# A change to a kernel

A Trainium2 kernel in raw Bass. Each change is traced through the code before it is run; then its result is given, and at the end why.

## The inputs

From the reference program:

~~~python
D_MODEL = 1024
BATCH = 1
SEQ = 1024
DEPTH = 2
PLE_DIM = 256
N_HEADS_DIFF = 4
DIFF_HEAD_DIM = 128
DIFF_HALF = DIFF_HEAD_DIM // 2
N_HEADS_FOX = 4
FOX_HEAD_DIM = 128
DIFF_W = N_HEADS_DIFF * DIFF_HEAD_DIM
FOX_W = N_HEADS_FOX * FOX_HEAD_DIM
MIX_W_EVEN = DIFF_W + FOX_W
EVEN_IN = 3 * DIFF_W + 3 * FOX_W + N_HEADS_FOX
Q_BLOCK = 128
GLA_HEADS = 4
GLA_DK = (D_MODEL // 2) // GLA_HEADS
GLA_DV = D_MODEL // GLA_HEADS
GLA_LOWRANK = 16
GLA_GATE_NORM = 16.0
GLA_CHUNK = 64
MIX_W_ODD = GLA_HEADS * GLA_DV
ODD_IN = 2 * GLA_HEADS * GLA_DK + 2 * GLA_HEADS * GLA_DV + GLA_LOWRANK
D_FF = 4 * D_MODEL
EPS = 1e-6
N_EVEN = (DEPTH + 1) // 2
N_ODD = DEPTH // 2
kernel_name = "hybrid_diff_fox_gla_trunk"
_drawn_inputs = setup_inputs
def setup_inputs(seed: int = 0) -> dict:
    key = jax.random.key(seed)
    ks = jax.random.split(key, 32)
    def nrm(k, shape, scale):
        return jax.random.normal(k, shape, jnp.float32) * scale
    def gain(k, shape):
        return 1.0 + 0.02 * jax.random.normal(k, shape, jnp.float32)
    return {
        "x": nrm(ks[0], (BATCH, SEQ, D_MODEL), 1.0),
        "p": nrm(ks[1], (DEPTH, BATCH, SEQ, PLE_DIM), 1.0),
        "norm_mix": gain(ks[2], (DEPTH, D_MODEL)),
        "norm_mlp": gain(ks[3], (DEPTH, D_MODEL)),
        "norm_ple": gain(ks[4], (DEPTH, D_MODEL)),
        "norm_final": gain(ks[5], (D_MODEL,)),
        "even_w_in": nrm(ks[6], (N_EVEN, D_MODEL, EVEN_IN), D_MODEL ** -0.5),
        "even_b_f": jax.random.uniform(ks[7], (N_EVEN, N_HEADS_FOX), jnp.float32, 1.0, 4.0),
        "lam_q1": nrm(ks[8], (N_EVEN, DIFF_HALF), 0.1),
        "lam_k1": nrm(ks[9], (N_EVEN, DIFF_HALF), 0.1),
        "lam_q2": nrm(ks[10], (N_EVEN, DIFF_HALF), 0.1),
        "lam_k2": nrm(ks[11], (N_EVEN, DIFF_HALF), 0.1),
        "diff_subln": gain(ks[12], (N_EVEN, DIFF_HEAD_DIM)),
        "even_w_o": nrm(ks[13], (N_EVEN, MIX_W_EVEN, D_MODEL), MIX_W_EVEN ** -0.5),
        "odd_w_in": nrm(ks[14], (N_ODD, D_MODEL, ODD_IN), D_MODEL ** -0.5),
        "odd_w_gk": nrm(ks[15], (N_ODD, GLA_LOWRANK, GLA_HEADS * GLA_DK), GLA_LOWRANK ** -0.5),
        "odd_b_gk": nrm(ks[16], (N_ODD, GLA_HEADS * GLA_DK), 0.1),
        "gla_onorm": gain(ks[17], (N_ODD, GLA_DV)),
        "odd_w_o": nrm(ks[18], (N_ODD, MIX_W_ODD, D_MODEL), MIX_W_ODD ** -0.5),
        "w_up": nrm(ks[19], (DEPTH, D_MODEL, D_FF), D_MODEL ** -0.5),
        "w_down": nrm(ks[20], (DEPTH, D_FF, D_MODEL), D_FF ** -0.5),
        "w_ple_gate": nrm(ks[21], (DEPTH, D_MODEL, D_MODEL), D_MODEL ** -0.5),
        "w_ple_proj": nrm(ks[22], (DEPTH, PLE_DIM, D_MODEL), PLE_DIM ** -0.5),
    }
def setup_inputs(seed=0):
    import zlib
    import numpy as np
    out = dict(_drawn_inputs(seed))
    spreads = {}
    factors = {'norm_ple': 49.634,
     'norm_final': 7.282,
     'lam_k1': 8.0,
     'lam_q2': 8.0,
     'diff_subln': 5.114,
     'odd_b_gk': 3.101,
     'gla_onorm': 30.901,
     'norm_mlp': 2.786}
    for name, (base, spread) in spreads.items():
        noise = np.random.default_rng([zlib.crc32(name.encode()), seed]).standard_normal(out[name].shape)
        drawn = base * np.exp(spread * noise) if base else spread * noise
        out[name] = __import__('jax').numpy.asarray(drawn.astype(out[name].dtype))
    for name, factor in factors.items():
        out[name] = (out[name] * factor).astype(out[name].dtype)
    return out
~~~

## The kernel

This version passes the check below. Parts that the changes do not touch are left out, as marked.

~~~python
from contextlib import ExitStack
import concourse.bass as bass
from concourse import mybir
from concourse.alu_op_type import AluOpType as ALU
F32 = mybir.dt.float32
F32R = mybir.dt.float32r
I32 = mybir.dt.int32
ACT = mybir.ActivationFunctionType
AX = mybir.AxisListType.X
ds = bass.ds
P = 128
D = 1024
SEQ = 1024
KT = D // P
HALF = SEQ // 2
NQT = SEQ // P
# ... lines 17 to 26 left out
HEADS = 8
DIFF_HEADS = 4
FIRST_PRODUCTS = 26
GLA_HEADS = 4
DK = 128
DV = 256
LOWRANK = 16
LEVELS = 7
EPS = 1e-6
# ... lines 36 to 42 stand in the diff
O_ORDER = [0, 1, 2, 4, 5, 6, 3, 7]
PANELS_MIX = 1 + 3 * HEADS
# ... lines 45 to 47 left out
GROUPS_LATE = [(0, HALF), (HALF, HALF // 2), (HALF + HALF // 2, HALF // 2)]
# ... lines 49 to 91 left out
    def at(self, add=0):
        v = self.c + add
        for k, r in self.terms:
            v = r * k + v
        return v
    def cols(self, n, scale=None, add=0):
        s = self.times(n if scale is None else scale)
        return ds(s.at(add), n)
class Chain:
    def __init__(self, eng, sem):
        self.eng, self.sem, self.base, self.n = eng, sem, Idx(0), 0
    def link(self, ins):
        self.n += 1
        ins.then_inc(self.sem, 1)
        self.eng.wait_ge(self.sem, self.base.at(self.n))
    def enter(self, reg, steps, start=0):
# ... lines 108 to 126 left out
PLAN = [plan_layer(0), plan_layer(1)]
# ... lines 128 to 141 left out
RAMP = {(15, 2): [(0, 0)], (15, 3): [(0, 1), (0, 2)], (15, 4): [(0, 3), (1, 0)], (15, 5): [(0, 4), (0, 5), (1, 1)],
# ... lines 143 to 146 left out
def taken_in(n, j):
    found = list(RAMP.get((n, j), []))
# ... lines 149 to 186 left out
def build_trunk(nc, x_t, p_t, panels, folds, gains, b_f, lam_vec, g_sub, w_gk, b_gk, g_on, out_t):
# ... lines 188 to 191 left out
    ctx = ExitStack()
    with ctx:
# ... lines 194 to 202 left out
        def sb(name, shape, dt=F32):
            return ctx.enter_context(nc.sbuf_tensor(name, shape, dt))
        def sem(name):
            return ctx.enter_context(nc.semaphore(name))
# ... lines 207 to 231 left out
        v_t, c_row, q_raw, k_raw, lmask_built = m["v_t"], m["c_row"], m["q_raw"], m["k_raw"], m["lmask_built"]
        p_hi = [b_lo[:, KT - 1].rearrange("p (k n) -> p k n", k=2), a_hi[:, 4].rearrange("p (k n) -> p k n", k=2)]
        o_raw1, dec, lev, att = m["o_raw1"], m["dec"], m["lev"], m["att"]
        q_dec, k_dec, k_tok, gl_t, resets = m["q_dec"], m["k_dec"], m["k_tok"], m["gl_t"], m["resets"]
        m = overlay(
            [("h", [P, KT, SEQ], F32)],
            [("q_hi", [P, SEQ], F32R), ("q_lo", [P, SEQ], F32R), ("k_hi", [P, SEQ], F32R),
             ("k_lo", [P, SEQ], F32R), ("v_hi", [P, NQT, P], F32R), ("v_lo", [P, NQT, P], F32R),
             ("prob", [P, 2, SEQ], F32)],
            [("q_t", [P, SEQ], F32), ("k_t", [P, SEQ], F32), ("vg_t", [P, 2, SEQ], F32),
# ... lines 242 to 247 stand in the diff
        whi = sb("whi", [P, 2, KT, P], F32R)
        wlo = sb("wlo", [P, 2, KT, P], F32R)
        rstd = sb("rstd", [P, SEQ])
        m = overlay([("sumsq", [P, 2, HALF], F32)],
                    [("q2_rest", [P, SEQ], F32R)])
        sumsq, q2_rest = m["sumsq"], m["q2_rest"]
        m = overlay([("zt", [P, 2, HALF], F32), ("zs", [P, 2, HALF], F32)],
                    [("cm", [P, SEQ], F32R), ("q1_rest", [P, SEQ], F32R)])
# ... lines 256 to 273 stand in the diff
        GSUB, BF, BGK, GON = 10, 11, 12, 16
        LAM1, LAM2 = 18, 19
        NEG, L, RL = 20, 24, 28
        C2 = 32
        SEL = 36
# ... lines 279 to 281 left out
        gemm_ps = ctx.enter_context(nc.psum_tensor("gemm_ps", [P, 2, HALF], F32))
        s_ps = ctx.enter_context(nc.psum_tensor("s_ps", [P, 2, SEQ], F32))
# ... lines 284 to 300 left out
        gains_loaded, const_loaded, const_ready = sem("gains_loaded"), sem("const_loaded"), sem("const_ready")
        gp_const, lam_exp, ph_ready = sem("gp_const"), sem("lam_exp"), sem("ph_ready")
# ... lines 303 to 306 left out
        scores_ready, negmax_ready, exp_ready, w_ready = (sem("scores_ready"), sem("negmax_ready"),
# ... lines 308 to 311 left out
        pv_ready, o_evacuated = sem("pv_ready"), sem("o_evacuated")
        sub_sq, sub_sum, sub_ms, sub_root, sub_done = (sem("sub_sq"), sem("sub_sum"), sem("sub_ms"),
# ... lines 314 to 319 stand in the diff
        raw_scaled = sem("raw_scaled")
        sig_ready, h_ready, o_gated = sem("sig_ready"), sem("h_ready"), sem("o_gated")
# ... lines 322 to 424 left out
            return {"T1": (b11, b12, b11), "T3": (b12, b12, b22), "T2": (b11, b22, b11), "T4": (b21, b21, b11)}[name]
# ... lines 426 to 431 stand in the diff
            return a_hi[:, k]
        def late_lo(k):
            return a_hi[:, LATE + k]
        def late_bank(n):
            return s_ps[:, n // 2, n % 2 * HALF:n % 2 * HALF + GROUPS_LATE[n][1]]
        def group_cols(t, n):
            return t.rearrange("p h n -> p (h n)")[:, GROUPS_LATE[n][0]:sum(GROUPS_LATE[n])]
        def half_cols(half):
            return slice(half * HALF, (half + 1) * HALF)
# ... lines 441 to 443 left out
        def _(sp):
# ... lines 445 to 456 left out
            for layer, st in enumerate(PLAN):
# ... lines 458 to 465 left out
                def wo_and_residual(o, first):
                    if first and layer == 1:
                        sp.wait_ge(gla_o, GLA_HEADS * NQT)
# ... lines 469 to 472 left out
                    if first and layer == 0:
                        sp.wait_ge(scores_ready, task(Idx(HEADS - 1), NQT - 1, 0, False).at(1))
# ... lines 475 to 484 left out
                if layer == 0:
                    sp.wait_ge(o_evacuated, 4 * HEADS + 1)
# ... lines 487 to 603 left out
        def _(pe):
            def product(out, hi_w, lo_w, hi_x, lo_x, start, stop):
                nc.tensor.matmul(out, hi_w, hi_x, start=start, stop=False, skip_group_check=True)
                nc.tensor.matmul(out, hi_w, lo_x, start=False, stop=False, skip_group_check=True)
                return nc.tensor.matmul(out, lo_w, hi_x, start=False, stop=stop, skip_group_check=True)
# ... lines 609 to 636 left out
            def filler(share, first):
                done = [0]
                def fill(point):
# ... lines 640 to 654 left out
            def attention(hd, diff, share):
                maps = 2 if diff else 1
                if share is NO_SHARE:
                    def fill(point):
# ... lines 659 to 661 left out
                else:
                    fill = filler(share, hd.times(3) + (PLAN[0]["heads"] + 3))
                def scores(i, mp):
                    keys = (i + 1) * P
                    bank_pair = mp if diff else i % 2
                    qs = slice(i * P, (i + 1) * P)
                    for c0 in range(0, keys, HALF):
                        c1 = min(keys, c0 + HALF)
                        out = s_ps[:, bank_pair, c0:c1]
                        if not diff and c0 and i >= 2 and GROUPS[i - 2] == 2:
                            pe.wait_ge(tr_lo, hd.times(GROUPS_HEAD).at(sum(GROUPS[:i - 1])))
                        if diff:
# ... lines 674 to 687 stand in the diff
                        if g == 1:
                            between()
# ... lines 690 to 695 left out
                        row = prob[:, 1, row_place(i, (i + 1) * P)] if diff else prob[:, i % 2]
# ... lines 697 to 700 left out
                def values(c):
                    groups = sum(GROUPS[:2 * c + 2])
                    pe.wait_ge(tr_lo, hd.times(GROUPS_HEAD).at(groups - GROUPS[2 * c + 1] + 1))
                    pe.wait_ge(o_evacuated, hd.times(4).at(c + 1))
                    for j in range(2 * c + 2):
                        if j == 4:
                            pe.wait_ge(tr_lo, hd.times(GROUPS_HEAD).at(groups))
                        q0 = P if j == 2 * c + 1 else 0
# ... lines 709 to 716 stand in the diff
                        pe.wait_ge(q_second_ready, hd.times(2).at(mp + 1))
                    scores(0, mp)
                first_row(0)
                fill(0)
                pe.wait_ge(unit_free, hd.times(6).at(8))
                pe.wait_ge(o_evacuated, hd.times(4).at(1))
                for t in range(NQT):
                    last = nc.tensor.transpose(to_ps[:, t * P:(t + 1) * P], v_t[:, t * P:(t + 1) * P], ident[:])
# ... lines 725 to 727 left out
                fill(1)
                for i in range(NQT):
                    for mp in range(2):
                        if i + 1 < NQT and mp < maps:
                            if diff:
                                pe.wait_ge(exp_ready, task(hd, i, mp, diff).at(1))
                            elif i >= 1:
# ... lines 735 to 740 stand in the diff
                        values(i // 2 - 1)
                    if not diff and i == 1:
                        pe.wait_ge(sub_sq, hd.at(1 - SUB_LAG))
                        for half in range(2):
# ... lines 745 to 757 stand in the diff
                fill = filler(share, first)
                pe.wait_ge(unit_free, v_panel.times(2).at(2))
                if share.units != 8:
                    pe.wait_ge(on_ms, hd.at())
                for t in range(2):
                    for c in range(NQT):
                        last = nc.tensor.transpose(s_ps[:, t, c * P:(c + 1) * P], vg_t[:, t, c * P:(c + 1) * P], ident[:])
                last.then_inc(vtok_sum, 1)
                fill(0)
# ... lines 767 to 952 left out
            def late_sums(n):
# ... lines 954 to 956 left out
                ins = nc.tensor.matmul(out, ones[:], group_cols(sumsq[:], n), start=True, stop=not last,
                                       skip_group_check=True)
                if last:
                    pe.wait_ge(sq_ready, LATE_SQUARES + LATE_UNITS)
                    ins = nc.tensor.matmul(out, ones[:], zs[:, (LATE_UNITS - 1) % 2, 0:size], start=False, stop=True,
                                           skip_group_check=True)
                ins.then_inc(norm_sum, 1)
            for k in range(LATE_UNITS):
                _, c, size = late_tile(k)
# ... lines 966 to 976 left out
        def _(gp):
            steps = Chain(gp, g_step)
            gp.dma_start(gcol[:], gains).then_inc(gains_loaded, 16)
            gp.dma_start(colc[:, GSUB:GSUB + 1], g_sub).then_inc(const_loaded, 16)
# ... lines 981 to 987 stand in the diff
                                               base=0, pattern=[[-1, P]], channel_multiplier=1))
            steps.link(nc.gpsimd.memset(colc[:, SEL:SEL + DIFF_HEADS], 0.0))
            for row in (0, LOW_ROW):
# ... lines 991 to 998 stand in the diff
                gp.wait_ge(sq_ready, a.at(1))
                return a
            def tile_squares(n, o, first):
                for half in range(2):
                    a = add_squares(n, o, half)
                    if first:
                        if n >= 1:
                            gp.wait_ge(norm_sum, 2 * n)
                        nc.gpsimd.tensor_copy(sumsq[:, half], zs[:, half]).then_inc(sq_added, 1)
# ... lines 1008 to 1153 left out
        def _(act):
# ... lines 1155 to 1157 left out
            def w_hi(p):
# ... lines 1159 to 1163 left out
                A(whi[:, p.parity], wraw[:, p.parity], ACT.Copy).then_inc(w_hi_ready, 1)
            def finish(n, o, half, next_hi):
# ... lines 1166 to 1169 left out
                if next_hi is not None:
                    A(next_hi[:, o.cols(1), half_cols(half)].rearrange("p a n -> p (a n)"), src, ACT.Copy,
                      scale=gcol[:, o.cols(1, add=KT * n)]).then_inc(x_hi_ready, 1)
                A(zs[:, half], src, ACT.Square).then_inc(sq_ready, 1)
            def ln_exp_tables():
                nc.scalar.preload_act_table_set("natural_log_exp_and_others")
            def norm_root_of(n, src=s_ps[:, 0]):
                for half in range(2):
                    act.wait_ge(norm_sum, 2 * n + half + 1)
                    r = rstd[:, half_cols(half)]
                    A(r, src[:, half_cols(half)], ACT.Ln, scale=1.0 / D, bias=eps).then_inc(norm_ms, 1)
                    act.wait_ge(norm_ms, 2 * n + half + 1)
                    A(r, r, ACT.Exp, scale=-0.5).then_inc(norm_root, 1)
# ... lines 1183 to 1193 left out
            def split_q(mp):
                own = map_rows(mp)
                A(q_twice[mp][own], q_raw[own], ACT.Copy).then_inc(qk_hi_ready, 1)
            def second_q(mp):
                own, other = map_rows(mp), map_rows(1 - mp)
                A(q_twice[mp][other], q_raw[own], ACT.Copy).then_inc(q_second_ready, 1)
            def split_qk(hd, diff):
                if not diff:
                    act.wait_ge(unit_free, hd.times(6).at(6))
                    A(q_hi[:], q_raw[:], ACT.Copy).then_inc(qk_hi_ready, 1)
                    A(k_hi[:], k_raw[:], ACT.Copy).then_inc(qk_hi_ready, 1)
# ... lines 1205 to 1209 left out
            def split_gates(hd):
                A(cm[0:GATE_ROWS], c_row[0:GATE_ROWS], ACT.Copy,
                  scale=colc[0:GATE_ROWS, hd.cols(1, add=SEL - DIFF_HEADS)]).then_inc(cm_hi_ready, 1)
            def split_o(src, o, halves=(0, 1)):
                for half in halves:
                    A(a_hi[:, o.cols(1), half_cols(half)].rearrange("p a n -> p (a n)"),
                      src[:, o.cols(1), half_cols(half)].rearrange("p a n -> p (a n)"),
                      ACT.Copy).then_inc(x_hi_ready, 1)
            def attention(hd, diff, share, following, next_diff):
# ... lines 1219 to 1224 left out
                def exps(i, mp):
                    n = (i + 1) * P
# ... lines 1227 to 1233 stand in the diff
                act.wait_ge(vt_ready, hd.at(1))
                A(v_hi[:].rearrange("p a n -> p (a n)"), to_ps[:], ACT.Copy).then_inc(v_hi_ready, 1)
                if not diff:
                    A(v_t[:], o_raw[:, hd.cols(1, scale=1, add=-SUB_LAG)].rearrange("p a n -> p (a n)"),
# ... lines 1238 to 1241 left out
                for i in range(NQT):
# ... lines 1243 to 1245 left out
                    if diff:
                        n, c = (i + 1) * P, RL + 2 * (i % 2)
                        act.wait_ge(coef_ready, hd.times(2 * NQT).at(2 * i + 1))
                        row = prob[:, 0, row_place(i, n)]
                        A(row, row, ACT.Copy, scale=colc[:, c:c + 1]).then_inc(scaled_ready, 1)
# ... lines 1251 to 1263 left out
                    for g in range(GROUPS[i]):
                        n = min(4, i + 1 - 4 * g)
                        act.wait_ge(tr_ready, hd.times(GROUPS_HEAD).at(done + 1))
                        A(pt_hi[:, 4 * g:4 * g + n, (i % 2) * P:(i % 2 + 1) * P],
                          turned(i, g, diff)[:, 0:n * P].rearrange("p (j q) -> p j q", q=P),
                          ACT.Copy).then_inc(tr_hi, 1)
                        done += 1
                        if ahead and g == 0:
# ... lines 1272 to 1277 stand in the diff
                            last = A(v_t[:, half_cols(half)], s_ps[:, half, HALF:SEQ], ACT.Ln, scale=1.0 / P, bias=eps)
                        last.then_inc(sub_ms, 1)
                        act.wait_ge(sub_ms, hd.at(1 - SUB_LAG))
                        A(v_t[:], v_t[:], ACT.Exp, scale=-0.5).then_inc(sub_root, 1)
                    take(4 * i + 5)
                    if ahead:
                        split_k(hd + 1, 1)
                        split_q(1)
# ... lines 1286 to 1293 stand in the diff
                        split_o(o_raw, Idx(O_ORDER[i]))
                take(len(share.counts))
                if last_head:
                    act.wait_ge(o_evacuated, 4 * HEADS + 1)
                    split_o(o_raw, Idx(O_ORDER[KT - 1]))
            def log_sigmoid_part(x, t):
                steps.link(A(t, x, ACT.Abs))
                steps.link(A(t, t, ACT.Exp, scale=-1.0))
                return A(t, t, ACT.Ln, bias=colc[0:x.shape[0], ONE:ONE + 1])
# ... lines 1303 to 1305 left out
            def output_gate(p, halves=(0, 1), tables=True):
                for half in halves:
                    act.wait_ge(unit_free, p.times(2).at(half + 1))
                    A(zs[:, half], zt[:, half], ACT.Sigmoid).then_inc(sig_ready, 1)
                if tables:
                    ln_exp_tables()
            def gla_head(hd, share, first, following):
# ... lines 1313 to 1322 left out
                for e in range(LEVELS + 2):
                    act.wait_ge(dec_in, hd.times(LEVELS + 2).at(e + 1))
                    if e > LEVELS:
                        A(lev[:], lev[:], ACT.Exp).then_inc(dec_exp, 1)
                    elif e == LEVELS:
                        A(dec[:], b_cum[:], ACT.Exp)
                        A(colc[:, EB:EB + NQT], b_cum[:, P - 1:SEQ:P], ACT.Exp).then_inc(dec_exp, 1)
                    else:
                        A(dec[:], dec[:], ACT.Exp).then_inc(dec_exp, 1)
# ... lines 1332 to 1334 left out
                A(k_tok[:], to_ps[:], ACT.Copy).then_inc(ktok_ready, 1)
# ... lines 1336 to 1349 left out
                A(dec[:], s_ps[:, 0], ACT.Ln, scale=1.0 / DV, bias=eps).then_inc(on_ms, 1)
                act.wait_ge(on_ms, hd.at(1))
                A(dec[:], dec[:], ACT.Exp, scale=-0.5).then_inc(on_root, 1)
# ... lines 1353 to 1357 left out
            def rest_of_layer(layer):
# ... lines 1359 to 1453 left out
                def next_hi(o, half):
# ... lines 1455 to 1462 left out
                    A(b_hi[:, o, half_cols(half)], piece(o, half), ACT.Copy,
                      scale=g(st["norm"] + 2, o)).then_inc(x_hi_ready, 1)
# ... lines 1465 to 1591 left out
            def late_w_hi(k):
# ... lines 1593 to 1595 left out
                A(late_hi(k), wraw[:, n % 2].rearrange("p k m -> p (k m)"), ACT.Copy).then_inc(w_hi_ready, 1)
            def late_gates():
                def gate(k):
# ... lines 1599 to 1601 left out
                    A(zs[:, k % 2, 0:size], zt[:, k % 2, 0:size], ACT.Sigmoid).then_inc(sig_ready, 1)
                def square(k):
                    o, c, size = late_tile(k)
                    act.wait_ge(h_ready, 16 + 2 * (KT - LATE) + k + 1)
                    A(zs[:, k % 2, 0:size], h[:, o, c:c + size], ACT.Square).then_inc(sq_ready, 1)
                def root(n):
# ... lines 1608 to 1611 left out
                    A(r, late_bank(n), ACT.Ln, scale=1.0 / D, bias=eps).then_inc(norm_ms, 1)
                    act.wait_ge(norm_ms, 2 * 6 + n + 1)
                    A(r, r, ACT.Exp, scale=-0.5).then_inc(norm_root, 1)
# ... lines 1615 to 1633 left out
            def first_hi(o, half):
                act.wait_ge(x_first if (o, half) == (0, 0) else x_loaded[o], 16)
                A(a_hi[:, o, half_cols(half)], h[:, o, half_cols(half)], ACT.Copy,
                  scale=gcol[:, o:o + 1]).then_inc(x_hi_ready, 1)
# ... lines 1638 to 1644 left out
                    square_first(o - 1, half)
                    first_hi(o, half)
# ... lines 1647 to 1656 stand in the diff
            A(colc[:, LAM1:LAM1 + 2], colc[:, LAM1:LAM1 + 2], ACT.Exp).then_inc(lam_exp, 1)
            w_hi(Idx(3))
            act.wait_ge(fl_ready, 1)
            log_sigmoid_part(prob[0:GATE_ROWS, 0], prob[0:GATE_ROWS, 1]).then_inc(fl_log, 1)
# ... lines 1661 to 1697 left out
        def _(dve):
            steps = Chain(dve, v_step)
            V = nc.vector
            def w_lo(p):
# ... lines 1702 to 1704 left out
                if isinstance(p.at(), int) and p.at() == PLAN[1]["mix"]:
                    raw, split = (t[:, p.parity].rearrange("p k (g c) -> p k g c", c=2 * LOWRANK)[:, :, :, LOWRANK:]
                                  for t in (wraw, whi))
                    V.tensor_tensor(split, raw, split, ALU.subtract).then_inc(w_lo_ready, 1)
                    return
                V.tensor_tensor(wlo[:, p.parity], wraw[:, p.parity], whi[:, p.parity],
                                ALU.subtract).then_inc(w_lo_ready, 1)
            def tile_of(t, o, half):
                return t[:, o.cols(1), half_cols(half)].rearrange("p a n -> p (a n)")
            def split_lo(n, o, half, x, hi, lo):
                dve.wait_ge(x_hi_ready, x.at(1))
                V.scalar_tensor_tensor(tile_of(lo, o, half), tile_of(h, o, half), gcol[:, o.cols(1, add=KT * n)],
                                       tile_of(hi, o, half), ALU.mult, ALU.subtract).then_inc(x_lo_ready, 1)
# ... lines 1718 to 1738 left out
            def q_rest_of(mp):
                own = map_rows(mp)
                V.tensor_tensor(q_rest[mp][own], q_raw[own], q_twice[mp][own],
                                ALU.subtract).then_inc(qk_lo_ready, 1)
            def split_qk(hd, diff):
# ... lines 1744 to 1748 left out
                for n, (raw, hi, lo) in enumerate(((q_raw, q_hi, q_lo), (k_raw, k_hi, k_lo))):
                    dve.wait_ge(qk_hi_ready, hd.times(2).at(n + 1))
                    V.tensor_tensor(lo[:], raw[:], hi[:], ALU.subtract).then_inc(qk_lo_ready, 1)
            def split_gates(hd):
                dve.wait_ge(cm_hi_ready, hd.at(1 - DIFF_HEADS))
                low = slice(LOW_ROW, GATE_ROWS)
                V.scalar_tensor_tensor(cm[low], c_row[low], colc[low, hd.cols(1, add=SEL - DIFF_HEADS)],
                                       cm[low], ALU.mult, ALU.subtract).then_inc(cm_lo_ready, 1)
            def split_o(src, x, o, halves=(0, 1)):
                for n, half in enumerate(halves):
                    dve.wait_ge(x_hi_ready, x.at(n + 1))
                    V.tensor_tensor(tile_of(a_lo, o, half), tile_of(src, o, half), tile_of(a_hi, o, half),
                                    ALU.subtract).then_inc(x_lo_ready, 1)
# ... lines 1762 to 1768 left out
            def attention(hd, diff, share, following, next_diff):
# ... lines 1770 to 1773 left out
                ahead = following and next_diff
                def negmax(i, mp):
# ... lines 1776 to 1783 stand in the diff
                                  to_ps[:, HALF:HALF + 256]).then_inc(o_evacuated, 1)
                for mp in range(maps):
                    negmax(0, mp)
                dve.wait_ge(v_hi_ready, hd.at(1))
                V.tensor_tensor(v_lo[:].rearrange("p a n -> p (a n)"), to_ps[:], v_hi[:].rearrange("p a n -> p (a n)"),
                                ALU.subtract).then_inc(v_lo_ready, 1)
# ... lines 1790 to 1810 left out
                for i in range(NQT):
# ... lines 1812 to 1814 left out
                    if last_head and i:
                        if O_ORDER[i - 1] == DIFF_HEADS - 1:
                            dve.wait_ge(sub_done, DIFF_HEADS)
                        split_o(o_raw, Idx(x_o + 2 * (i - 1)), Idx(O_ORDER[i - 1]))
                    if diff:
# ... lines 1820 to 1822 left out
                        V.scalar_tensor_tensor(prob[:, 1, at], prob[:, 1, at], colc[:, C2 + c + 1:C2 + c + 2],
                                               prob[:, 0, at], ALU.mult, ALU.add).then_inc(w_ready, 1)
# ... lines 1825 to 1833 left out
                    for g in range(GROUPS[i]):
# ... lines 1835 to 1837 left out
                        q = slice((i % 2) * P, (i % 2 + 1) * P)
                        V.tensor_tensor(pt_lo[:, 4 * g:4 * g + n, q],
                                        turned(i, g, diff)[:, 0:n * P].rearrange("p (j q) -> p j q", q=P),
# ... lines 1841 to 1853 stand in the diff
                        V.scalar_tensor_tensor(o, o, colc[:, GSUB:GSUB + 1], v_t[:], ALU.mult,
# ... lines 1855 to 1866 left out
                if last_head:
                    dve.wait_ge(o_evacuated, 4 * HEADS + 1)
# ... lines 1869 to 1892 left out
            def evacuate_gate(hd, p, u):
                t, half = u // 2, u % 2
                dve.wait_ge(unit_ready, p.times(2).at(half + 1))
                V.tensor_tensor(zt[:, half], bank(half), rstd[:, half_cols(half)], ALU.mult).then_inc(unit_free, 1)
# ... lines 1897 to 1904 left out
            def keep_gate(p, u):
                half = u % 2
                dve.wait_ge(unit_ready, p.times(2).at(half + 1))
                V.tensor_tensor(zt[:, half], bank(half), rstd[:, half_cols(half)], ALU.mult).then_inc(unit_free, 1)
                if half:
                    for hf in range(2):
                        dve.wait_ge(sig_ready, SIG_MIX1 + 4 * (GLA_HEADS - 1) + hf + 1)
# ... lines 1912 to 2039 left out
            def rest_of_layer(layer):
# ... lines 2041 to 2084 left out
                        V.scalar_tensor_tensor(C11, b["A"], 0.0, rstd[:, half_cols(0)], ALU.max,
                                               ALU.mult).then_inc(fold_read, 1)
# ... lines 2087 to 2116 left out
                        V.tensor_tensor(u2, b["A"], u2, ALU.add).then_inc(fold_read, 1)
# ... lines 2118 to 2127 left out
                        V.tensor_tensor(out, b["A" if j == 2 else "E" if j == 6 else "D"], out, ALU.add).then_inc(fold_read, 1)
# ... lines 2129 to 2324 left out
                    return
                w_lo(Idx(st["tail"] + 8))
# ... lines 2327 to 2334 stand in the diff
            w_lo(Idx(0))
            total = sumsq[:].rearrange("p h n -> p (h n)")
# ... lines 2337 to 2342 left out
            for o in range(KT):
# ... lines 2344 to 2346 left out
                    w_lo(Idx(1))
                if o >= 2:
# ... lines 2349 to 2354 stand in the diff
            V.tensor_reduce(colc[:, LAM1:LAM1 + 2], k_raw[:, 256:384].rearrange("p (t n) -> p t n", t=2), AX,
                            ALU.add).then_inc(const_ready, 1)
            w_lo(Idx(2))
            dve.wait_ge(ph_ready, 1)
            V.memset(q1_rest[64:128].bitcast(F32), 0.0)
            V.memset(cm[:].bitcast(F32), 0.0)
            norm_scale(0)
            V.memset(q2_rest[0:64].bitcast(F32), 0.0)
# ... lines 2363 to 2370 left out
            V.tensor_scalar(prob[0:F, 0], prob[0:F, 0], colc[0:F, BF:BF + 1], None, ALU.add).then_inc(fl_ready, 1)
# ... lines 2372 to 2377 left out
            for u in range(2, 4):
                evacuate_raw(Idx(0), u, s_ps[:, 1, half_cols(u % 2)])
            dve.wait_ge(fl_log, 1)
            log_sigmoid(prob[0:F, 0], prob[0:F, 1], 1.0)
            steps.link(V.memset(prob[0:F, 0], 1.0))
            V.tensor_tensor_scan(c_row[0:F], prob[0:F, 0], prob[0:F, 1], 0.0, ALU.mult,
                                 ALU.add).then_inc(fl_done, 1)
            for mp in range(2):
                k_rest_of(Idx(0), mp)
# ... lines 2387 to 2392 stand in the diff
            for hd in range(DIFF_HEADS, HEADS):
# ... lines 2394 to 2410 stand in the diff
            steps.link(V.memset(resets[:], 1.0))
            steps.link(V.memset(resets[:, 0:SEQ:P], 0.0))
# ... lines 2413 to 2416 left out
            gk_start(Idx(0), s_ps[:, 1])
# ... lines 2418 to 2438 left out
            def take(k):
                _, c, size = late_tile(k)
# ... lines 2441 to 2463 left out
def kernel(**inputs):
# ... lines 2465 to 2489 left out
    for hd in range(HEADS):
# ... lines 2491 to 2503 left out
    arrays = {
# ... lines 2505 to 2509 left out
        "b_f": twice(a["even_b_f"].reshape(1, DIFF_HEADS)).T,
        "lam_vec": np.concatenate([a["lam_q1"], a["lam_k1"], a["lam_q2"], a["lam_k2"]]),
        "g_sub": a["diff_subln"].reshape(P, 1),
        "w_gk": np.concatenate([a["odd_w_gk"][0]] * (P // LOWRANK)),
        "b_gk": a["odd_b_gk"].reshape(GLA_HEADS, DK).T,
        "g_on": a["gla_onorm"].reshape(2, P).T,
# ... lines 2516 to 2522 stand in the diff
    build_trunk(nc, *args)
# ... lines 2524 to 2526 left out
~~~

## The check

Each version is built for the chip and then run in the instruction-level simulator with its race detector on. The run must end, and the outputs must be finite and agree with the reference within bounds. A version can fail by a data race, a semaphore race, a deadlock, NaN or inf, wrong values, a read of memory that it has not written, or a refusal by the build. The simulator fills memory that was never written with NaN and refuses most reads of bytes that still belong to an earlier tile.

## Change 1, to the kernel above

~~~diff
--- before.py
+++ after.py
@@ -36,7 +36,8 @@
 SIG_MIX1 = 2 * KT
 SIG_GATE1 = SIG_MIX1 + 4 * GLA_HEADS
 LAM_INIT = 0.8 - 0.6 * 1.0
-MASKED = -1.0e30
+MASKED = 1.0e30
+HUGE = 3.0e38
 LOW_ROW = 32
 GATE_ROWS = LOW_ROW + DIFF_HEADS
 SUB_LAG = DIFF_HEADS
@@ -242,6 +243,7 @@
              ("v_tok", [P, NQT, DV], F32), ("b_cum", [P, SEQ], F32), ("lmask", [P, 8, P], F32)],
         )
         h, prob = m["h"], m["prob"]
+        bias_even, edge_even = (ctx.enter_context(nc.sbuf_tensor(n, [P, SEQ], F32)) for n in ("bias_even", "edge_even"))
         q_hi, q_lo, k_hi, k_lo, v_hi, v_lo = (m[n] for n in ("q_hi", "q_lo", "k_hi", "k_lo", "v_hi", "v_lo"))
         q_t, k_t, vg_t, v_tok, b_cum, lmask = (m[n] for n in ("q_t", "k_t", "vg_t", "v_tok", "b_cum", "lmask"))
         wraw = sb("wraw", [P, 2, KT, P])
@@ -256,18 +258,15 @@
         zt, zs, cm, q1_rest = m["zt"], m["zs"], m["cm"], m["q1_rest"]
         ones = sb("ones", [P, P])
         ident = sb("ident", [P, P])
-        ident_r = sb("ident_r", [P, P], F32R)
-        mask_f = zt[:, 0, 0:P]
         q_twice, q_rest, k_pair = (q_hi, q_lo), (q1_rest, q2_rest), (k_hi, k_lo)
-        mask_r = sb("mask_r", [P, P], F32R)
-        negones_r = sb("negones_r", [P, P], F32R)
+        mask_row = sb("mask_row", [P, SEQ])
+        ones_r = sb("ones_r", [P, P], F32R)
         gcol = sb("gcol", [P, 7 * KT])
         colc = sb("colc", [P, 64])
         state = sb("state", [P, 2, DV])
-        wgk_all = sb("wgk_all", [P, GLA_HEADS * DK])
+        wgk_all = k_raw[:, HALF:HALF + GLA_HEADS * DK]
         wgk_r = sb("wgk_r", [P, GLA_HEADS * DK], F32R)
         wgk_h = sb("wgk_h", [P, DK], F32R)
-        gl_r = sb("gl_r", [P, SEQ], F32R)
         lam_in = k_raw[:, 0:256]
         QS = 0
         ONE, NEGLAM = 8, 9
@@ -314,6 +313,7 @@
                                                        sem("sub_root"), sem("sub_done"))
         fl_ready, fl_log, fl_done = sem("fl_ready"), sem("fl_log"), sem("fl_done")
         cm_hi_ready, cm_lo_ready = sem("cm_hi_ready"), sem("cm_lo_ready")
+        bias_sum, bias_copied = sem("bias_sum"), sem("bias_copied")
         h_loaded = [sem("h_loaded0"), sem("h_loaded1")]
         h_spilled, p_loaded, out_stored = sem("h_spilled"), sem("p_loaded"), sem("out_stored")
         p_hi_ready, p_lo_ready = sem("p_hi_ready"), sem("p_lo_ready")
@@ -426,6 +426,8 @@
         def row_place(i, n):
             first = HALF * (i % 2) if i < 4 else 0
             return slice(first, first + n)
+        def gate_bias(hd):
+            return tuple(t[:].rearrange("p h n -> p (h n)") for t in (zs, sumsq)) if hd % 2 else (bias_even[:], edge_even[:])
         def turned(i, g, diff):
             return s_ps[:, i % 2, HALF:SEQ] if g and not diff else to_ps[:, 0:HALF]
         def late_hi(k):
@@ -674,14 +676,11 @@
                             k_both = k_pair[mp][:, c0:c1]
                             nc.tensor.matmul(out, q_twice[mp][:, qs], k_both, start=True, stop=False,
                                              skip_group_check=True)
-                            nc.tensor.matmul(out, q_rest[mp][:, qs], k_both, start=False, stop=False,
-                                             skip_group_check=True)
+                            last = nc.tensor.matmul(out, q_rest[mp][:, qs], k_both, start=False, stop=True,
+                                                    skip_group_check=True)
                         else:
-                            product(out, q_hi[:, qs], q_lo[:, qs], k_hi[:, c0:c1], k_lo[:, c0:c1], True, False)
-                            nc.tensor.matmul(out, negones_r[:], cm[:, c0:c1], start=False,
-                                             stop=False, skip_group_check=True)
-                    nc.tensor.matmul(s_ps[:, bank_pair, i * P:keys], ident_r[:], mask_r[:], start=False,
-                                     stop=True, skip_group_check=True).then_inc(scores_ready, 1)
+                            last = product(out, q_hi[:, qs], q_lo[:, qs], k_hi[:, c0:c1], k_lo[:, c0:c1], True, True)
+                    last.then_inc(scores_ready, 1)
                 def transposes(i, done, between):
                     pe.wait_ge(w_ready, hd.times(NQT).at(i + 1))
                     for g in range(GROUPS[i]):
@@ -709,8 +708,16 @@
                         last = product(to_ps[:, HALF + q0:HALF + 256], v_hi[:, j], v_lo[:, j],
                                        pt_hi[:, j, q0:256], pt_lo[:, j, q0:256], j == 0, j == 2 * c + 1)
                     last.then_inc(pv_ready, 1)
-                if not diff:
-                    pe.wait_ge(cm_lo_ready, hd.at(1 - DIFF_HEADS))
+                bias_ahead = DIFF_HEADS <= hd.at() + 1 < HEADS
+                def bias_sums():
+                    n = hd.at() + 1 - DIFF_HEADS
+                    pe.wait_ge(cm_lo_ready, n + 1)
+                    if not diff:
+                        pe.wait_ge(sub_ms, hd.at(1 - SUB_LAG))
+                    for half in range(2):
+                        last = nc.tensor.matmul(s_ps[:, half, HALF:SEQ], ones_r[:], cm[:, half_cols(half)],
+                                                start=True, stop=True)
+                    last.then_inc(bias_sum, 1)
                 def first_row(mp):
                     pe.wait_ge(qk_lo_ready, hd.times(2).at(mp + 1 if diff else 2))
                     if diff:
@@ -735,6 +742,8 @@
                                 pe.wait_ge(exp_ready, task(hd, i - 1, 0, diff).at(1))
                             if not diff and i == 3:
                                 pe.wait_ge(sub_ms, hd.at(1 - SUB_LAG))
+                            if bias_ahead and i == 3:
+                                pe.wait_ge(bias_copied, hd.at() + 2 - DIFF_HEADS)
                             scores(i + 1, mp)
                         fill(4 * i + mp + 2)
                     if i >= 2 and i % 2 == 0:
@@ -745,13 +754,15 @@
                             last = nc.tensor.matmul(s_ps[:, half, HALF:SEQ], ones[:], v_t[:, half_cols(half)],
                                                     start=True, stop=True)
                         last.then_inc(sub_sum, 1)
+                    if bias_ahead and i == 2:
+                        bias_sums()
                     transposes(i, sum(GROUPS[:i]), lambda: fill(4 * i + 4))
                     fill(4 * i + 5)
                 values(3)
             def gk_sums(hd, out=to_ps):
                 pe.wait_ge(gk_w, hd.at(1))
                 for half in range(2):
-                    last = nc.tensor.matmul(out[:, half_cols(half)], wgk_h[:], gl_r[:, half_cols(half)],
+                    last = nc.tensor.matmul(out[:, half_cols(half)], wgk_h[:], q2_rest[:, half_cols(half)],
                                             start=True, stop=True)
                 last.then_inc(gk_sum, 1)
             def gla_head(hd, share, first, v_panel, following):
@@ -981,7 +992,7 @@
             gp.dma_start(colc[0:GATE_ROWS, BF:BF + 1], b_f).then_inc(const_loaded, 16)
             gp.dma_start(colc[:, BGK:BGK + GLA_HEADS], b_gk).then_inc(const_loaded, 16)
             gp.dma_start(colc[:, GON:GON + 2], g_on).then_inc(const_loaded, 16)
-            gp.dma_start(wgk_all[:], w_gk).then_inc(const_loaded, 16)
+            gp.dma_start(wgk_all, w_gk).then_inc(const_loaded, 16)
             gp.dma_start(lam_in, lam_vec.rearrange("a n -> (a n)").partition_broadcast(P)).then_inc(const_loaded, 16)
             steps.link(nc.gpsimd.memset(ident[:], 0.0))
             steps.link(nc.gpsimd.affine_select(out=ident[:], in_=ident[:], compare_op=ALU.not_equal, fill=1.0,
@@ -991,8 +1002,9 @@
                 sel = colc[:, SEL:SEL + DIFF_HEADS]
                 steps.link(nc.gpsimd.affine_select(out=sel, in_=sel, compare_op=ALU.not_equal, fill=1.0, base=-row,
                                                    pattern=[[-1, DIFF_HEADS]], channel_multiplier=1))
-            steps.link(nc.gpsimd.memset(mask_f, 0.0))
-            nc.gpsimd.affine_select(out=mask_f, in_=mask_f, compare_op=ALU.is_ge, fill=MASKED,
+            steps.link(nc.gpsimd.memset(mask_row[:], 0.0))
+            diagonal = mask_row[:, SEQ - P:SEQ]
+            nc.gpsimd.affine_select(out=diagonal, in_=diagonal, compare_op=ALU.is_ge, fill=MASKED,
                                     base=0, pattern=[[-1, P]], channel_multiplier=1).then_inc(gp_const, 1)
             def add_squares(n, o, half):
                 a = o.times(2) + (16 * n + half)
@@ -1227,7 +1239,7 @@
                     act.wait_ge(negmax_ready, task(hd, i, mp, diff).at(1))
                     pair = mp if diff else i % 2
                     c = 2 * (i % 2) + mp
-                    A(prob[:, pair, row_place(i, n) if diff else slice(0, n)], s_ps[:, pair, 0:n], ACT.Exp, bias=colc[:, NEG + c:NEG + c + 1],
+                    A(prob[:, pair, row_place(i, n) if diff else slice(0, n)], s_ps[:, pair, 0:n], ACT.Exp, scale=-1.0, bias=colc[:, NEG + c:NEG + c + 1],
                       accum_out=colc[:, L + c:L + c + 1]).then_inc(exp_ready, 1)
                 for mp in range(maps):
                     exps(0, mp)
@@ -1272,6 +1284,10 @@
                             second_q(0)
                     if 3 <= i < NQT - 1 and diff:
                         exps(i + 1, 1)
+                    if i == 2 and DIFF_HEADS <= hd.at() + 1 < HEADS:
+                        act.wait_ge(bias_sum, hd.at() + 2 - DIFF_HEADS)
+                        bias, _ = gate_bias(hd.at() + 1)
+                        A(bias.rearrange("p (a n) -> p a n", a=2), s_ps[:, :, HALF:SEQ], ACT.Copy).then_inc(bias_copied, 1)
                     if i == 1 and not diff:
                         act.wait_ge(sub_sum, hd.at(1 - SUB_LAG))
                         for half in range(2):
@@ -1286,8 +1302,8 @@
                         second_q(1)
                     elif i + 1 == NQT and following:
                         split_qk(hd + 1, next_diff)
-                        if not diff:
-                            split_gates(hd + 1)
+                        if hd.at() + 2 < HEADS:
+                            split_gates(hd + 2)
                     if last_head and i < KT - 1:
                         if O_ORDER[i] == DIFF_HEADS - 1:
                             act.wait_ge(sub_done, DIFF_HEADS)
@@ -1647,10 +1663,8 @@
             for half in range(2):
                 square_first(KT - 1, half)
             act.wait_ge(gp_const, 1)
-            A(ident_r[:], ident[:], ACT.Copy)
-            A(mask_r[:], mask_f, ACT.Copy)
             act.wait_ge(const_ready, 1)
-            A(negones_r[:], ones[:], ACT.Copy, scale=-1.0).then_inc(ph_ready, 1)
+            A(ones_r[:], ones[:], ACT.Copy).then_inc(ph_ready, 1)
             w_hi(Idx(2))
             norm_root_of(0)
             act.wait_ge(const_ready, 2)
@@ -1776,8 +1790,22 @@
                     n = (i + 1) * P
                     dve.wait_ge(scores_ready, task(hd, i, mp, diff).at(1))
                     c = NEG + 2 * (i % 2) + mp
-                    V.tensor_reduce(colc[:, c:c + 1], s_ps[:, mp if diff else i % 2, 0:n], AX, ALU.max,
-                                    negate=True).then_inc(negmax_ready, 1)
+                    if diff:
+                        row = s_ps[:, mp, 0:n]
+                        V.tensor_tensor_reduce(row, row, mask_row[:, SEQ - n:SEQ], 1.0, HUGE, ALU.add, ALU.min,
+                                               colc[:, c:c + 1]).then_inc(negmax_ready, 1)
+                        return
+                    bias, edge = gate_bias(hd.at())
+                    if i == 0:
+                        dve.wait_ge(bias_copied, hd.at(1 - DIFF_HEADS))
+                    found = HUGE
+                    if i:
+                        row = s_ps[:, i % 2, 0:i * P]
+                        found = colc[:, c + 1:c + 2]
+                        steps.link(V.tensor_tensor_reduce(row, row, bias[:, 0:i * P], 1.0, HUGE, ALU.add, ALU.min, found))
+                    row = s_ps[:, i % 2, i * P:n]
+                    V.tensor_tensor_reduce(row, row, edge[:, i * P:n], 1.0, found, ALU.add, ALU.min,
+                                           colc[:, c:c + 1]).then_inc(negmax_ready, 1)
                 def evacuate(c):
                     dve.wait_ge(pv_ready, hd.times(4).at(c + 1))
                     V.tensor_copy(o_raw[:, hd.cols(1), c * 256:(c + 1) * 256].rearrange("p a n -> p (a n)"),
@@ -1841,13 +1869,19 @@
                                         pt_hi[:, 4 * g:4 * g + n, q], ALU.subtract).then_inc(tr_lo, 1)
                         if ahead and i + 1 == NQT and g == 0:
                             k_rest_of(hd + 1, 0)
+                    if i == 2 and DIFF_HEADS <= hd.at() + 1 < HEADS:
+                        dve.wait_ge(bias_copied, hd.at() + 2 - DIFF_HEADS)
+                        bias, edge = gate_bias(hd.at() + 1)
+                        V.tensor_tensor(edge.rearrange("p (b n) -> p b n", n=P), bias.rearrange("p (b n) -> p b n", n=P),
+                                        mask_row[:, SEQ - P:SEQ].rearrange("p (b n) -> p b n", b=1).to_broadcast([P, NQT, P]),
+                                        ALU.add)
                     take(4 * i + 5)
                     if diff and 3 <= i < NQT - 1:
                         coefficients(i + 1)
                     if i + 1 == NQT and following and not ahead:
                         split_qk(hd + 1, next_diff)
-                        if not diff:
-                            split_gates(hd + 1)
+                        if hd.at() + 2 < HEADS:
+                            split_gates(hd + 2)
                     if not diff and i == 3:
                         dve.wait_ge(sub_root, hd.at(1 - SUB_LAG))
                         o = o_raw[:, hd.cols(1, add=-SUB_LAG)].rearrange("p a n -> p (a n)")
@@ -2327,8 +2361,8 @@
                 for o in range(3, KT):
                     gate(Idx(o))
             V.memset(ones[:], 1.0).then_inc(const_ready, 1)
-            V.memset(colc[:, QS:QS + DIFF_HEADS], 64 ** -0.5).then_inc(o_evacuated, 1)
-            V.memset(colc[:, QS + DIFF_HEADS:QS + HEADS], 128 ** -0.5)
+            V.memset(colc[:, QS:QS + DIFF_HEADS], -(64 ** -0.5)).then_inc(o_evacuated, 1)
+            V.memset(colc[:, QS + DIFF_HEADS:QS + HEADS], -(128 ** -0.5))
             V.memset(colc[:, EPSC:EPSC + 1], EPS)
             steps.link(V.memset(colc[:, ONE:ONE + 1], 1.0))
             dve.wait_ge(gains_loaded, 16)
@@ -2349,6 +2383,9 @@
                     first_add(o - 1)
             first_add(KT - 1)
             dve.wait_ge(const_loaded, 16 * 6)
+            steps.link(V.tensor_copy(wgk_r[:], wgk_all))
+            for rows in (slice(P // 4, P // 2), slice(3 * P // 4, P)):
+                steps.link(V.tensor_tensor(wgk_r[rows], wgk_all[rows], wgk_r[rows], ALU.subtract))
             for t in range(2):
                 steps.link(V.tensor_tensor(k_raw[:, 256 + t * 64:256 + (t + 1) * 64], lam_in[:, 2 * t * 64:(2 * t + 1) * 64],
                                            lam_in[:, (2 * t + 1) * 64:(2 * t + 2) * 64], ALU.mult))
@@ -2387,6 +2424,7 @@
                 q_rest_of(mp)
                 evacuate_raw(Idx(0), 4 + mp)
             split_gates(Idx(DIFF_HEADS))
+            dve.wait_ge(gp_const, 1)
             for hd in range(DIFF_HEADS):
                 attention(Idx(hd), True, DIFF_SHARE, True, hd < DIFF_HEADS - 1)
             dve.wait_ge(masks_stored, 16)
@@ -2394,17 +2432,14 @@
                 attention(Idx(hd), False, FOX_SHARE if hd < HEADS - 1 else NO_SHARE, hd < HEADS - 1, False)
             rest_of_layer(0)
             st = PLAN[1]
-            steps.link(V.tensor_copy(wgk_r[:], wgk_all[:]))
-            for rows in (slice(P // 4, P // 2), slice(3 * P // 4, P)):
-                V.tensor_tensor(wgk_r[rows], wgk_all[rows], wgk_r[rows], ALU.subtract)
             norm_scale(st["norm"])
             for half in range(2):
                 dve.wait_ge(unit_ready, 2 * st["mix"] + half + 1)
                 V.tensor_tensor(gl_t[:, half_cols(half)], bank(half), rstd[:, half_cols(half)],
                                 ALU.mult).then_inc(unit_free, 1)
             dve.wait_ge(unit_free, 2 * st["mix"] + 2)
-            steps.link(V.tensor_copy(gl_r[:], gl_t[:]))
-            V.tensor_tensor(gl_r[P // 2:P], gl_t[P // 2:P], gl_r[P // 2:P], ALU.subtract)
+            steps.link(V.tensor_copy(q2_rest[:], gl_t[:]))
+            V.tensor_tensor(q2_rest[P // 2:P], gl_t[P // 2:P], q2_rest[P // 2:P], ALU.subtract)
             V.tensor_copy(wgk_h[:], wgk_r[:, 0:DK]).then_inc(gk_w, 1)
             w_lo(Idx(st["mix"] + 2))
             V.memset(att[:], 0.0)
@@ -2516,7 +2551,7 @@
     }
     arrays = {k: np.ascontiguousarray(v) for k, v in arrays.items()}
     assert arrays["panels"].shape == (PANELS, P, D)
-    nc = bacc.Bacc("TRN2", target_bir_lowering=False, num_devices=1, dynamic_dma_scratch_size=8192)
+    nc = bacc.Bacc("TRN2", target_bir_lowering=False, num_devices=1, dynamic_dma_scratch_size=4096)
     args = [nc.dram_tensor(k, v.shape, mybir.dt.from_np(v.dtype), kind="ExternalInput").ap()
             for k, v in arrays.items()]
     args.append(nc.dram_tensor("out_t", [KT, P, SEQ], F32, kind="ExternalOutput").ap())
~~~

### Trace

1. Hunks in order.
 - `MASKED` becomes +1e30, and `HUGE` is added.
 - `bias_even` and `edge_even` are added, each [P, 1024] F32.
 - `ident_r`, `mask_f`, `mask_r`, `negones_r` and `gl_r` go. `mask_row` and `ones_r` come. `wgk_all` becomes `k_raw[:, 512:1024]`.
 - Semaphores `bias_sum` and `bias_copied` are added, with the helper `gate_bias`.
 - PE: scores lose the gate and mask matmuls. `bias_sums` writes `s_ps[:, half, HALF:SEQ]` at i == 2, and scores(4) waits for `bias_copied`. `gk_sums` reads `q2_rest`.
 - GpSimd: builds `mask_row`.
 - ACT: exp takes `scale=-1.0`, the bias is copied, gates are split two heads ahead, and `ones_r` replaces three constants.
 - DVE: `tensor_tensor_reduce` replaces the max, `edge` is built, `QS` is negated, and the `wgk_r` split moves early.
 - Scratch goes from 8192 to 4096.

2. Signs. The printed `QS` columns are negated, so the score bank holds -s. The old `negones_r` matmul gave s - c. The new ones sum gives c, and -s + c is its negative. `affine_select` keeps 0 where p - j >= 0 and fills +1e30 elsewhere, so masked entries become about 1e30. The min over the row is -max, and `exp(-1*v + min)` is exp(s - max), which is 0 where masked. `HUGE` = 3e38 is below the fp32 maximum. For a diff row, `mask_row[:, SEQ-n:SEQ]` puts the diagonal block on the last 128 columns: n = 128 gives 896:1024, n = 1024 gives all. The signs agree. Whether a left-out GLA line also reads `QS` is not visible.

3. FOX rows. Row i = 0: `found = HUGE`, and only `edge[:, 0:128]` is used. Row i = 3: columns 0:384 add `bias` and the min goes to `colc[c+1]`; columns 384:512 add `edge` and start from `found`. Row 7 covers 0:896 and 896:1024. Could the second instruction read a stale scalar? VectorE does not make that safe by itself, as the Trainium skill's VectorE page warns under its DRAIN section, but `steps.link` waits for the first one's increment. Only the second increments `negmax_ready`, so ACT's count is still one per task. Column c+1 (21 or 23) was last read by ACT in diff head 3; exp_ready, the PE scores and scores_ready order that before the write.

4. Operand rules. Each reduce has one PSUM input (`row`) and one SBUF input; the skill's PSUM page allows a single PSUM tensor input for VectorE. The output is fp32, in place. The pointer scalar and the SBUF tensor both start at partition 0. The PE bias product takes F32R on both sides, `ones_r` and `cm`, and writes 512 columns per half, which is one bank. ACT then reads [P, 2, 512] across two banks.

5. Banks at i == 2. Does `bias_sums` overwrite live data? scores(3) has keys = 512 and touches only 0:512. In head 3 the upper banks last held row 7 of head 2, and `exp_ready` waits in head 3 put those ACT reads first. In heads 4 to 6 the upper banks hold the sub-norm sums; `pe.wait_ge(sub_ms, hd.at(1 - SUB_LAG))` follows ACT's Ln of both halves. The turned blocks of the previous FOX head were covered by `tr_lo` in `values(3)`. The next user, scores(4) at i == 3, waits `bias_copied` >= hd-2: 1, 2, 3, 4 for heads 3..6. ACT increments once in each. So no collision appears.

6. Cycles. PE at i = 2 needs `sub_ms` from ACT's i = 1, which needs PE's `sub_sum` at i = 1, already issued. PE then issues `bias_sum` before transposes(2). ACT does its tr_hi of i = 2, then waits `bias_sum`; DVE does tr_lo, then waits `bias_copied`. PE's scores(4) comes after, and the printed parts show neither ACT nor DVE needing it before those points. The exact placement of `exps(i+1)` for FOX lies in lines left out. No cycle is visible.

7. `cm` lifetime. Gates 4 are split before the loop, then heads 3, 4 and 5 split 5, 6 and 7 at i = 7; heads 0 to 2 are `ahead` and do not enter. PE waits `cm_lo_ready` >= n+1: head 3 needs 1, head 4 needs 2, head 6 needs 4, all supplied before that head. Can ACT overwrite `cm` while PE reads it? ACT has already waited `bias_sum` in that same head, and DVE follows through `cm_hi_ready`. The removed `cm_lo_ready` wait guarded only the removed gate product. Closed.

8. Shared bytes. Odd heads use `zs` and `sumsq`, which overlay `q1_rest` and `q2_rest`. First write: head 4, i = 2, for head 5. PE's last read of the rests was in head 3, and ACT writes after a later PE matmul's `bias_sum`; matmuls finish in order. DVE writes `edge` after `bias_copied`. Head 6 rewrites `bias_even` after head 5's PE, by which time head 4's DVE reads have led to exps. For head 7, ACT's residual squares into `zs` need output products that follow head 7's exps. Ordered.

9. `edge` has no increment of its own. Does DVE read it too soon? After it DVE issues `tr_lo` and `qk_lo_ready` increments, PE waits for the latter before the next head's scores, and DVE waits `scores_ready`. Completion of a later VectorE instruction therefore stands between. The first negmax waits `bias_copied` as well, which orders ACT's copy.

10. `q2_rest` for `gl_r`. DVE writes it after `norm_scale` and the unit waits, when the norm's sums over `sumsq` have been consumed. The copy is linked before the subtraction, and `gk_w` comes from a later DVE instruction. GpSimd rewrites `sumsq` only on `sq_ready` of the output projection, after all GLA heads on PE. All 1024 columns are written first.

11. `wgk_all`. DMA into `k_raw[:, 512:1024]`; `lam_in` uses 0:256 and products 256:384, disjoint. Six DMAs increment `const_loaded`, and DVE waits 96 before `tensor_copy(wgk_r, wgk_all)`. All three steps are linked, and later `k_raw` evacuations are on DVE. The late reads were removed. The other overlay alternatives are not printed.

12. Constants. DVE now waits `gp_const` before the first diff head, covering `mask_row`. PE's `ones_r` read follows `cm_lo_ready`, whose DVE producer waited `ph_ready`. ACT kept `gp_const`, so `ident` stays covered.

13. Space. Added: 8192 + 4096 + 512 = 12800. Removed: 1536 + 2048 + 4096 = 7680. Growth is 5120, less 4096 of scratch: 1024 bytes. The total cannot be formed.

14. Weighing. No printed line leads to a fault. The riskiest new access is PE's `bias_sums` into the upper score banks, closed by `sub_ms` before and `pe.wait_ge(bias_copied, ...)` after. What remains is unseen: other uses of `QS`, the total space and the builder's view of a pointer start for the reduction. The forecast is that the version passes.

Verdict before the run: it passes the check (chance of passing: 75 in 100).

### Result

The version passed the check. It also gave the right result on a Trainium2 chip.

## Why change 1 passed

A near version failed with a data race:

~~~text
PsumBankConflict: PSUM bank conflict (core 0): DVE READ(s_ps) and the earlier Activation READ(s_ps) both use PSUM bank 3, partitions 0-31, and nothing orders them: the earlier instruction is Activation instruction #213 and engine DVE is only synchronized with Activation instructions through #212.
Prior Instruction I-15561 : ACT Activation wait:S[bias_sum]>=1 out=[dt.float32@bias_even_set:[[1024, 128], [1, 1024]]] in=[dt.float32@s_ps_set+512:[[2048, 128], [1024, 2], [1, 512]], 0, 1, 0] func=ActivationFunctionType.Copy  update:S[bias_copied]++1
[cut]
~~~

From that version to this one:

~~~diff
--- before.py
+++ after.py
@@ -314,5 +314,5 @@
         fl_ready, fl_log, fl_done = sem("fl_ready"), sem("fl_log"), sem("fl_done")
         cm_hi_ready, cm_lo_ready = sem("cm_hi_ready"), sem("cm_lo_ready")
-        bias_sum, bias_copied, edge_made = sem("bias_sum"), sem("bias_copied"), sem("edge_made")
+        bias_sum, bias_copied = sem("bias_sum"), sem("bias_copied")
         h_loaded = [sem("h_loaded0"), sem("h_loaded1")]
         h_spilled, p_loaded, out_stored = sem("h_spilled"), sem("p_loaded"), sem("out_stored")
@@ -745,5 +745,4 @@
                             if bias_ahead and i == 3:
                                 pe.wait_ge(bias_copied, hd.at() + 2 - DIFF_HEADS)
-                                pe.wait_ge(edge_made, hd.at() + 2 - DIFF_HEADS)
                             scores(i + 1, mp)
                         fill(4 * i + mp + 2)
@@ -1872,10 +1871,9 @@
                             k_rest_of(hd + 1, 0)
                     if i == 2 and DIFF_HEADS <= hd.at() + 1 < HEADS:
-                        dve.wait_ge(bias_sum, hd.at() + 2 - DIFF_HEADS)
-                        _, edge = gate_bias(hd.at() + 1)
-                        V.tensor_tensor(edge.rearrange("p (a b n) -> p a b n", a=2, n=P),
-                                        s_ps[:, :, HALF:SEQ].rearrange("p a (b n) -> p a b n", n=P),
-                                        mask_row[:, SEQ - P:SEQ].rearrange("p (a b n) -> p a b n", a=1, b=1).to_broadcast([P, 2, 4, P]),
-                                        ALU.add).then_inc(edge_made, 1)
+                        dve.wait_ge(bias_copied, hd.at() + 2 - DIFF_HEADS)
+                        bias, edge = gate_bias(hd.at() + 1)
+                        V.tensor_tensor(edge.rearrange("p (b n) -> p b n", n=P), bias.rearrange("p (b n) -> p b n", n=P),
+                                        mask_row[:, SEQ - P:SEQ].rearrange("p (b n) -> p b n", b=1).to_broadcast([P, NQT, P]),
+                                        ALU.add)
                     take(4 * i + 5)
                     if diff and 3 <= i < NQT - 1:
~~~

PE's `bias_sums` leaves the gate sums in `s_ps[:, half, HALF:SEQ]`, and two engines then need them at i == 2. ACT copies them to `bias`. DVE builds `edge`. In the passing version DVE first does `dve.wait_ge(bias_copied, hd.at() + 2 - DIFF_HEADS)` and takes its input from `bias`, which is SBUF. That `V.tensor_tensor` has no PSUM operand, so it cannot meet ACT in a bank, and the same wait orders ACT's write of `bias` before DVE's read.

The near version waited on `bias_sum` alone and read `s_ps[:, :, HALF:SEQ]`. PE's increment freed ACT and DVE together. The message names ACT's copy, instruction #213, with `wait:S[bias_sum]>=1`, and a DVE read of bank 3; DVE was synchronized with ACT only through #212. The DVE instruction is cut from the message, so that it is the edge build is likely; the changed lines fit it.

The rule comes from the message and the skill's PSUM page: two engines on one bank and quadrant must be ordered, even when both only read. That page reports reads raising `PSUM_COLLISION` on trn2; the near version on a chip is not run.

The later overwrite by scores(4) is held by `pe.wait_ge(bias_copied, hd.at() + 2 - DIFF_HEADS)`; without DVE's PSUM read no `edge_made` wait is needed.

The trace in hindsight. The forecast was right. Steps 5 and 9 decided it, though only partly: they order PE's overwrite and DVE's read after ACT's copy, but no step asks whether ACT and DVE could read the upper banks together, which is the near version's fault.

Step 8 is false in "Head 6 rewrites `bias_even`": `gate_bias(hd.at() + 1)` in head 6 is head 7's, so `zs` and `sumsq`. `bias_even` is written in head 3 for head 4 and in head 5 for head 6.

The result settles the doubts about space in step 13, about the pointer start of the reduction in step 14, and about other uses of `QS` in step 2. Steps 6, 10 and 11 leaned on left-out lines for the FOX `exps` placement, the sumsq users and the other overlay views.

To carry over. When one PSUM result feeds two engines, check that a wait separates even their reads of each bank, or that the second engine reads an SBUF copy after the first engine's completion increment.
